# A change to a kernel

A Trainium2 kernel in raw Bass. Each change is traced through the code before it is run; then its result is given, and at the end why.

## The inputs

From the reference program:

~~~python
D_MODEL = 2048
BATCH = 1
SEQ = 256
DEPTH = 1
HEAD_DIM = 128
SB_HEADS = D_MODEL // (2 * HEAD_DIM)
RET_HEADS = D_MODEL // (2 * HEAD_DIM)
SB_WIDTH = SB_HEADS * HEAD_DIM
RET_WIDTH = RET_HEADS * HEAD_DIM
MIX_WIDTH = SB_WIDTH + RET_WIDTH
IN_WIDTH = 4 * SB_WIDTH + 4 * RET_WIDTH
Q_BLOCK = 128
RET_CHUNK = 128
ROPE_BASE = 10000.0
EPS = 1e-6
DEPTH_2 = 2
N_MEM = 256
SC_WIDTH = 1024
SC_KERNEL = 3
SSD_HEADS = 32
SSD_HEAD_DIM = 64
SSD_WIDTH = SSD_HEADS * SSD_HEAD_DIM
SSD_STATE = 128
SSD_GROUPS = 4
SSD_CONV = 4
SSD_CHUNK = 128
SSD_CONV_DIM = SSD_WIDTH + 2 * SSD_GROUPS * SSD_STATE
DT_MIN = 0.001
DT_MAX = 0.1
MLA_HEADS = 16
MLA_Q_RANK = 768
MLA_KV_RANK = 512
MLA_NOPE = 128
MLA_ROPE = 64
MLA_V = 128
MLA_WIDTH = MLA_HEADS * MLA_V
ROPE_THETA = 10000.0
MEM_HEADS = 4
MEM_HEAD_DIM = 128
MEM_WIDTH = MEM_HEADS * MEM_HEAD_DIM
EVEN_SPLITS = (SC_WIDTH, SC_WIDTH, SC_WIDTH, SC_WIDTH,
               SSD_WIDTH, SSD_CONV_DIM, SSD_HEADS, MEM_WIDTH, MEM_WIDTH)
def setup_inputs(seed=0):
    out = dict(first_inputs(seed))
    for name, value in second_inputs(seed + 1).items():
        if name != "x":
            out[name + "_2"] = value
    return out
def setup_inputs(seed=0):
    import zlib
    import numpy as np
    out = dict(_drawn_inputs(seed))
    spreads = {}
    factors = {'norm_gain': 3.391,
     'sb_q_gain': 8.0,
     'sb_k_gain': 8.0,
     'ret_norm_gain': 7.405,
     'mem_norm_w_2': 8.0,
     'ssd_conv_b_2': 7.192,
     'mem_k0_2': 4.096,
     'mem_v0_2': 3.28,
     'norm1_w_2': 6.436,
     'mla_q_norm_w_2': 8.0,
     'mla_kv_norm_w_2': 8.0,
     'mem_k1_2': 3.47,
     'mem_v1_2': 2.791}
    for name, (base, spread) in spreads.items():
        noise = np.random.default_rng([zlib.crc32(name.encode()), seed]).standard_normal(out[name].shape)
        drawn = base * np.exp(spread * noise) if base else spread * noise
        out[name] = __import__('jax').numpy.asarray(drawn.astype(out[name].dtype))
    for name, factor in factors.items():
        out[name] = (out[name] * factor).astype(out[name].dtype)
    return out
~~~

## The kernel

This version passes the check below. Parts that the changes do not touch are left out, as marked.

~~~python
from contextlib import ExitStack, contextmanager
import numpy as np
import concourse.bass as bass
from concourse import mybir
F32 = mybir.dt.float32
F32R = mybir.dt.float32r
I32 = mybir.dt.int32
ALU = mybir.AluOpType
ACT = mybir.ActivationFunctionType
AX = mybir.AxisListType.X
NP = 128
S = 256
KT = 16
HD = 128
D_MODEL = KT * NP
EPS = 1e-6
# ... lines 17 to 27 left out
def layout(*parts):
    at, found = 0, {}
    for name, n in parts:
        found[name] = at
        at += n
    return found, at
VEC, NVEC = layout(("c", 16), ("norm_gain", 16), ("b_ada", 48), ("ret_gain", 8), ("sb_q_gain", 1), ("sb_k_gain", 1),
                   ("mem_norm", 16), ("norm0", 16), ("norm1", 16), ("final_norm", 16), ("q_norm", 6), ("kv_norm", 4),
                   ("sc_w", 24), ("ssd_w", 96), ("ssd_b", 24), ("ssd_norm", 16), ("ssd_d", 16),
                   ("dt_bias", 1), ("a_log", 1))
CON, NCON = layout(("ones", 128), ("ident", 128), ("rot64", 128), ("dup", 128), ("rotdup", 128), ("mask", 384),
                   ("inv_freq", 1))
# ... lines 40 to 46 stand in the diff
ANGLE, C_SQ, C_RS, C_H, ROPE_T = 36, 34, 44, 46, 68
NTILE = 81
BA, BB, BC, BD = range(4)
class Gemm:
    def __init__(self, kt, blocks, src, x, cols=512, ready=None):
        self.chunks, self.blocks, self.src, self.x, self.cols, self.ready = kt // 2, blocks, src, x, cols, ready
        self.body = 1
# ... lines 54 to 58 left out
class Link:
    def __init__(self, eng, sem):
        self.eng, self.sem, self.n = eng, sem, 0
    def __call__(self, ins):
        self.n += 1
        ins.then_inc(self.sem, 1)
        self.eng.wait_ge(self.sem, self.n)
def at(start, n):
    return slice(start, start + n) if isinstance(start, int) else bass.ds(start, n)
@contextmanager
def turns(eng, n):
    if n == 1:
        yield 0
    else:
        with eng.Fori(0, n) as i:
            yield i
def rows2(w, row, col, cols):
    return w[at(row, 2 * NP), at(col, cols)].rearrange("(k p) n -> p k n", p=NP)
def columns(w, col0, cols=512):
    def src(block, chunk):
        return rows2(w, 2 * NP * chunk, col0 + block * cols, cols)
    return src
def build(nc, io):
    with ExitStack() as ctx:
        top = [-(-nc.sbuf_base // 64) * 64]
        def sb(name, shape, dt=F32, place=None):
            size = 4
            for n in shape[1:]:
                size *= n
            if place is None:
                place = top[0]
                top[0] += -(-size // 32) * 32
            assert place + size <= nc.sbuf_usable_end, name
            return nc.alloc_sbuf_tensor_at(name, shape, dt, offset=place)
        def sem(name):
            return ctx.enter_context(nc.semaphore(name))
        raw = sb("raw", [NP, SLOTS, 2, 512])
        w_hi = sb("w_hi", [NP, SLOTS, 2, 512], F32R)
        w_lo = sb("w_lo", [NP, SLOTS, 2, 512], F32R)
        xT = sb("xT", [NP, KT, S])
        kv_place = top[0]
        memkv = sb("memkv", [NP, 16, S])
        hA = sb("hA", [NP, KT, S], F32R)
        lA = sb("lA", [NP, KT, S], F32R)
        p_place = top[0]
        P = sb("P", [NP, NTILE, S])
        W = sb("W", [NP, 2048])
        vec = sb("vec", [NP, NVEC])
# ... lines 107 to 121 stand in the diff
        cqL = sb("cqL", [NP, 6, S], F32R, place=in_p(ZC + 6))
        kvH = sb("kvH", [NP, 4, S], F32R, place=kv_place)
        kvL = sb("kvL", [NP, 4, S], F32R, place=kv_place + 4 * S * 4)
        pos_i = sb("pos_i", [NP, S], I32, place=in_p(ANGLE + 6))
        psG = ctx.enter_context(nc.psum_tensor("psG", [NP, 2 * SETS, 512], F32))
        psH = ctx.enter_context(nc.psum_tensor("psH", [NP, 4, 512], F32))
        def V(name, i=0, n=1):
            return vec[:, at(VEC[name] + i, n)]
        def C(name, n=NP, rows=slice(0, NP)):
            return con[rows, CON[name]:CON[name] + n]
        def C1(name, n=NP):
            return con1[:, CON1[name]:CON1[name] + n]
        def tiles(t, n=1):
            return P[:, at(t, n), :].rearrange("p t s -> p (t s)")
        ones, ident = C("ones"), C("ident")
        raw_loaded = [sem(f"raw_loaded{i}") for i in range(SLOTS)]
# ... lines 138 to 149 stand in the diff
            "cv_acc cv_tap cv_e cv_s cv_done xt xd_done "
            "ss_G ss_gm ss_cb ss_arg ss_exp ss_M ss_y ss_o yb_e yb_y yb_sq yb_ss yb_rs yb_done "
            "ma_s ma_mx ma_p ma_pn ma_t ma_pt ma_o ma_y sc_cv sc_tap sc_e sc_done f2_e f2_y f2_ya f2_hi f2_lo "
            "rp_red rp_tab rk_rot rk_done rq_rot rq_done cn_sq cn_ss cn_rs cn_h cn_hi cn_lo "
            "ml_s ml_mx ml_p ml_pn ml_t ml_pt ml_o ml_y zc_e zc_done f3_y f3_hi f3_lo fin_sq fin_ss fin_rs fin_y"
        ).split()}
        def from_a(k):
            return hA[:, k, :], lA[:, k, :]
        def norm_ready(n):
            return lambda chunk: (q["nm_lo"], 16 * n + 2 * chunk + 2)
        def mem_src(block, chunk):
            return rows2(io["mem_w"], block * (KT * NP) + 2 * NP * chunk, 0, 512)
        h1 = dict(x=from_a, ready=norm_ready(1))
        G_MEM = Gemm(KT, 4, mem_src, from_a, ready=norm_ready(0))
        G_SBQK = Gemm(KT, 4, columns(io["w_in"], 0), **h1)
        G_SBV = Gemm(KT, 2, columns(io["w_in"], 2048), **h1)
        G_RTQK = Gemm(KT, 4, columns(io["w_in"], 4096), **h1)
        G_RTV = Gemm(KT, 2, columns(io["w_in"], 6144), **h1)
        G_SBZ = Gemm(KT, 2, columns(io["w_in"], 3072), **h1)
        G_RTZ = Gemm(KT, 2, columns(io["w_in"], 7168), **h1)
        G_OUT = Gemm(KT, 4, columns(io["w_out"], 0), from_a, ready=lambda c: (q["f1_lo"], c // 2 + 1))
        h2 = dict(x=from_a, ready=norm_ready(2))
        G_DT = Gemm(KT, 1, columns(io["w_in0"], 9216, NP), cols=NP, **h2)
        G_X0 = Gemm(KT, 2, columns(io["w_in0"], 6144), **h2)
        G_X1 = Gemm(KT, 4, columns(io["w_in0"], 7168), **h2)
        G_SZ0 = Gemm(KT, 2, columns(io["w_in0"], 4096), **h2)
        G_SZ1 = Gemm(KT, 2, columns(io["w_in0"], 5120), **h2)
        G_M = Gemm(KT, 2, columns(io["w_in0"], 9248), **h2)
        G_CZ = Gemm(KT, 2, columns(io["w_in0"], 3072), **h2)
        G_CV = Gemm(KT, 2, columns(io["w_in0"], 2048), **h2)
        G_CC = Gemm(KT, 2, columns(io["w_in0"], 1024), **h2)
        G_CB = Gemm(KT, 2, columns(io["w_in0"], 0), **h2)
        def from_ab(k):
            return from_a(k) if k < KT else (hB[:, k - KT, :], lB[:, k - KT, :])
        G_OUT0 = Gemm(28, 4, columns(io["w_out0"], 0), from_ab,
# ... lines 185 to 200 left out
        for before, g in zip(ORDER, ORDER[1:]):
            g.c0, g.b0 = before.c0 + before.blocks * before.chunks, before.b0 + before.blocks
        def landed(eng, g, blocks=None):
            eng.wait_ge(evacuated, g.b0 + (g.blocks if blocks is None else blocks) + SETS)
        def set_of(g, bb):
            return SETS * ((g.b0 + bb) % SETS)
        def load_weights(sp, g):
            with turns(sp, g.bodies) as i:
                for bb in range(g.body):
                    for c in range(g.chunks):
                        n = g.c0 + bb * g.chunks + c
                        per = g.body * g.chunks
                        src = g.src(i * g.body + bb, c)
                        sp.wait_ge(lo_ready, i * per + (n + 1))
# ... lines 215 to 229 left out
        def run_split(eng, split, g, hook=None, then=None, evacuate=None):
            per = g.body * g.chunks
            same = then is not None and then.cols == g.cols
            def turn(i, last):
                for bb in range(g.body):
# ... lines 235 to 243 left out
                    if evacuate:
                        done = g.c0 + (bb + 1) * g.chunks
                        eng.wait_ge(chunk_used, i * per + (done + CREDIT))
# ... lines 247 to 252 left out
        def run_products(pe, g, hook=None):
            per = g.body * g.chunks
            with turns(pe, g.bodies) as i:
                for bb in range(g.body):
                    bank = set_of(g, bb)
                    pe.wait_ge(evacuated, i * g.body + (g.b0 + bb + 1))
                    for c in range(g.chunks):
                        n = g.c0 + bb * g.chunks + c
                        s = n % SLOTS
                        if g.ready:
                            pe.wait_ge(*g.ready(c))
                        pe.wait_ge(lo_ready, i * per + (n + 1 + CREDIT))
                        for kk in range(2):
                            k = 2 * c + kk
                            x_hi, x_lo = g.x(k)
                            for f in range(g.cols // NP):
                                hi, lo = (w[:, s, kk, f * NP:f * NP + NP] for w in (w_hi, w_lo))
                                out = psG[:, bank + f // 2, (f % 2) * S:(f % 2 + 1) * S]
                                end = k == 2 * g.chunks - 1 and (f % 2 == 1 or f == g.cols // NP - 1)
                                nc.tensor.matmul(out, hi, x_hi, start=k == 0 and f % 2 == 0, stop=False)
                                nc.tensor.matmul(out, hi, x_lo, start=False, stop=False)
                                last = nc.tensor.matmul(out, lo, x_hi, start=False, stop=end)
                            if kk == 1:
                                last.then_inc(chunk_used, 1)
                            if hook:
                                hook(i, bb, k)
        def copy_out(tile0, per_block=4, last=None):
            def evacuate(block, bank):
                n = per_block
                out = P[:, at(tile0 + block * n, n), :]
                src = psG[:, bank:bank + 2, :].rearrange("p b (h s) -> p (b h) s", h=2)[:, 0:n, :]
                return nc.scalar.activation(out, src, ACT.Copy)
            return evacuate
        sb_a, sb_qk, sb_vt, sb_z = W[:, 0:1024], W[:, 1024:2048], work1[:, 0:512], work1[:, 512:1280]
        sb_sp, sb_v = work1[:, 1280:2048], work1[:, 1280:1792]
        rt_a, rt_qk, rt_vt, rt_at, rt_d, rt_v = sb_a, sb_qk, sb_vt, sb_z, sb_sp, sb_v
        GATED1 = [(SBQ, SBZ), (SBQ + 4, SBZ + 4), (RTQ, RTZ), (RTQ + 4, RTZ + 4)]
        ss_g, ss_d = W[:, 0:384], W[:, 384:1920].rearrange("p (j s) -> p j s", j=4)
        xdt = tiles(XDT, 16).rearrange("p (b c) -> p b c", b=2)
# ... lines 292 to 297 stand in the diff
            return P[:, SCB:SCB + 2, :] if n < MEM_HEADS else W[:, 512:1024].rearrange("p (b s) -> p b s", b=2)
        def mem_pt(n):
            return P[:, SCB + 2:SCB + 4, :] if n < MEM_HEADS else W[:, 1024:1536].rearrange("p (b s) -> p b s", b=2)
        def mem_tiles(n):
            layer, h = divmod(n, MEM_HEADS)
            return 8 * layer + h, 8 * layer + 4 + h, MQ + h
        def ml_z(k):
            return W[:, 512 + 384 * k:896 + 384 * k]
        def ml_pt(k):
            return W[:, 1280 + 384 * k:1664 + 384 * k]
        def q_tile(n):
            return QT + 3 * (n // 2) + n % 2
        block = ctx.enter_context(nc.Block())
        @block.sync
        def _(sp):
# ... lines 313 to 320 stand in the diff
                sp.dma_start(out[:, 4 * g:4 * g + 4, :], P[:, 4 * g:4 * g + 4, :]).then_inc(stored, 16)
# ... lines 322 to 343 stand in the diff
            pool.wait_ge(q["sb_y"], 4 + 1)
            pool.wait_ge(loaded["con1"], 16)
            landed(pool, G_RTV)
            cos2 = C1("cos", S).unsqueeze(1).broadcast_to([NP, 2, S])
            with turns(pool, 4) as i:
                pool.wait_ge(q["rt_y"], i + 1)
                nc.gpsimd.tensor_copy(rt_v, tiles(i * 2 + RTV, 2)).then_inc(q["rt_v"], 1)
                for part, t in enumerate((RTQ, RTK)):
                    nc.gpsimd.tensor_tensor(rt_a[:, part * 512:part * 512 + 512].rearrange("p (h s) -> p h s", h=2),
                                            P[:, at(i * 2 + t, 2), :], cos2, ALU.mult).then_inc(q["rt_t0"], 1)
            landed(pool, G_OUT0)
            pool.dma_start(pos_i[:, :], io["pos"]).then_inc(loaded["pos"], 16)
            pool.dma_start(C("mask", 384), io["mask_odd"]).then_inc(loaded["mask_odd"], 16)
        @block.scalar
        def _(act):
            f = nc.scalar.activation
# ... lines 360 to 377 stand in the diff
                    if shift is None:
                        f(hA[:, t, :], norm_h(t), ACT.Copy).then_inc(q["nm_hi"], 1)
                    else:
                        f(hA[:, t, :], norm_h(t), ACT.Identity, bias=shift[:, t:t + 1]).then_inc(q["nm_hi"], 1)
            def norm_root(dst, src, width, name, value):
                link(f(dst, src, ACT.Ln, scale=1.0 / width, bias=EPS))
                f(dst, dst, ACT.Exp, scale=-0.5).then_inc(q[name], value)
            def first(g):
                split_first(act, split_hi, g)
# ... lines 387 to 405 stand in the diff
                    act.wait_ge(q["sb_y"], n + 1)
                    f(sb_a[:, 0:512], tiles(n * 2 + SBQ, 2), ACT.Square).then_inc(q["sb_sq"], 1)
                    f(sb_a[:, 512:1024], tiles(n * 2 + SBK, 2), ACT.Square).then_inc(q["sb_sq"], 1)
                if p == 3:
                    act.wait_ge(q["sb_ssq"], n + 1)
                    f(sb_a.rearrange("p (b s) -> p b s", b=2), psH[:, BB:BC + 1, :], ACT.Ln, scale=1.0 / HD,
                      bias=EPS).then_inc(q["sb_ln"], 1)
                    act.wait_ge(q["sb_ln"], n + 1)
                    f(sb_a, sb_a, ACT.Exp, scale=-0.5).then_inc(q["sb_rs"], 1)
                if p == 9:
                    act.wait_ge(q["sb_az"], n + 1)
                    f(sb_sp, sb_sp, ACT.Exp, scale=-1.0).then_inc(q["sb_e"], 1)
                    act.wait_ge(q["sb_e"], n + 1)
                    f(sb_sp, sb_sp, ACT.Ln, bias=1.0).then_inc(q["sb_l"], 1)
                if p == 14:
                    act.wait_ge(q["sb_arg"], n + 1)
                    f(sb_z, sb_z, ACT.Exp).then_inc(q["sb_w"], 1)
            run(G_RTQK, sb_hook, then=G_RTV, evacuate=copy_out(RTQ))
            run(G_RTV, then=G_SBZ, evacuate=copy_out(RTV))
            landed(act, G_RTV)
            act.wait_ge(loaded["con1"], 16)
            def rt_hook(n, p):
                if p == 3:
                    act.wait_ge(q["rt_rot"], n + 1)
                    for h in range(2):
                        f(rt_d[:, h * 384:h * 384 + 384], C1("rel", 384), ACT.Exp,
                          scale=con1[:, CON1["log_gamma"] + 2 * n + h:CON1["log_gamma"] + 2 * n + h + 1]).then_inc(q["rt_D"], 1)
                if p == 11:
                    act.wait_ge(q["rt_xc"], n + 1)
                    f(rt_a[:, 512:1024], rt_a[:, 0:512], ACT.Square).then_inc(q["rt_sq"], 1)
                if p == 13:
                    act.wait_ge(q["rt_var"], n + 1)
                    f(rt_a[:, 512:1024], psH[:, BD, :], ACT.Ln, scale=1.0 / HD, bias=EPS).then_inc(q["rt_ln"], 1)
                    act.wait_ge(q["rt_ln"], n + 1)
                    f(rt_a[:, 512:1024], rt_a[:, 512:1024], ACT.Exp, scale=-0.5).then_inc(q["rt_rs"], 1)
# ... lines 441 to 445 left out
            for g in range(4):
                if g >= 2:
                    act.wait_ge(q["f1_y"], g - 1)
                f(gate_buf(g), tiles(GATED1[g][1], 4), ACT.Exp, scale=-1.0).then_inc(q["f1_e"], 1)
# ... lines 450 to 458 left out
            def dt_hook(bb, p):
                if bb == 0 and p == 3:
# ... lines 461 to 463 left out
                    f(P[0:32, DTP + 1, :], P[0:32, DTP + 1, :], ACT.Ln, bias=1.0).then_inc(q["dt_ln"], 1)
            def conv_hook(v, p):
                if p == 0:
                    act.wait_ge(evacuated, v + (G_X0.b0 + 1 + SETS))
                    act.wait_ge(q["cv_done"], v + 1)
                    for j in range(4):
                        f(P[:, CONV_ACC + j, :], P[:, at(v * 4 + (XS + j), 1), :], ACT.Identity,
                          scale=vec[:, at(v * 16 + (VEC["ssd_w"] + 4 * j + 3), 1)],
                          bias=vec[:, at(v * 4 + (VEC["ssd_b"] + j), 1)]).then_inc(q["cv_acc"], 1)
                if p == 7:
                    act.wait_ge(q["cv_tap"], v * 12 + 12)
                    f(tiles(CONV_E, 4), tiles(CONV_ACC, 4), ACT.Exp, scale=-1.0).then_inc(q["cv_e"], 1)
# ... lines 476 to 480 left out
            def ssd_hook(g, p):
                for half, base in ((0, 0), (1, 7)):
                    n, h0 = 2 * g + half, 8 * g + 4 * half
                    if p == base + 2:
# ... lines 485 to 488 left out
                        for j in range(4):
                            f(ss_d[:, j, 128:256], psH[:, BB + j // 2, (j % 2) * S + 128:(j % 2) * S + 256], ACT.Exp,
                              bias=P[:, SCOL, 64 + h0 + j:65 + h0 + j])
                        diagonal = ss_d.rearrange("p j (c s) -> p j c s", c=3)[:, :, 0::2, :]
                        f(diagonal, diagonal, ACT.Exp).then_inc(q["ss_exp"], 1)
# ... lines 494 to 497 left out
            def yb_hook(g, p):
                if p == 0:
                    act.wait_ge(q["yb_done"], g + 1)
                    f(W[:, 0:1024], tiles(SSZ + 4 * g, 4), ACT.Exp, scale=-1.0).then_inc(q["yb_e"], 1)
                if p == 7:
                    act.wait_ge(q["yb_y"], g + 1)
                    f(W[:, 1024:2048], tiles(XS + 4 * g, 4), ACT.Square).then_inc(q["yb_sq"], 1)
# ... lines 505 to 507 left out
            def mem_hook(n, scores, probs_t, p, at_exp, at_copy):
                if p == at_exp:
                    act.wait_ge(q["ma_mx"], n + 1)
                    for b in range(2):
                        ins = f(mem_p(n)[:, b, :], scores[:, b * S:b * S + S], ACT.Exp, scale=MEM_SCALE,
                                bias=col[:, 4 + b:5 + b], accum_out=col[:, 6 + b:7 + b])
# ... lines 514 to 524 left out
            def sc_hook(v, p):
                if p == 0:
# ... lines 527 to 529 left out
                    for j in range(4):
                        t = 4 * v + j
                        f(W[:, j * S:j * S + S], P[:, SCV + t, :], ACT.Identity,
                          scale=V("sc_w", 3 * t + 2)).then_inc(q["sc_tap"], 1)
                    f(W[:, 1024:2048], tiles(SCZ + 4 * v, 4), ACT.Exp, scale=-1.0).then_inc(q["sc_e"], 1)
# ... lines 535 to 538 left out
            f(W[:, 0:1024], tiles(MZ, 4), ACT.Exp, scale=-1.0).then_inc(q["f2_e"], 1)
# ... lines 540 to 548 left out
            def table_hook(bb, p):
                if bb == 1 and p == 1:
                    act.wait_ge(q["rp_red"], 1)
                    f(W[:, S:2 * S], P[:, ANGLE, :], ACT.Sin)
                    f(W[:, 0:S], P[:, ANGLE + 1, :], ACT.Sin).then_inc(q["rp_tab"], 1)
# ... lines 554 to 558 left out
            def c_norm_hook(bb, p):
                if bb == 0 and p == 0:
                    landed(act, G_C2)
                    f(tiles(C_SQ, 10), tiles(CT, 10), ACT.Square).then_inc(q["cn_sq"], 1)
# ... lines 563 to 577 left out
            def mla_hook(n, j):
# ... lines 579 to 581 left out
                if j == 2 and n < MLA_HEADS:
                    act.wait_ge(q["ml_mx"], n + 1)
                    c = 8 + 4 * (n % 2)
                    f(ml_z(n % 2)[:, 0:128], ml_z(n % 2)[:, 0:128], ACT.Exp, scale=MLA_SCALE,
                      bias=col[:, c:c + 1], accum_out=col[:, c + 2:c + 3])
                    f(ml_z(n % 2)[:, 128:384], ml_z(n % 2)[:, 128:384], ACT.Exp, scale=MLA_SCALE,
                      bias=col[:, c + 1:c + 2], accum_out=col[:, c + 3:c + 4]).then_inc(q["ml_p"], 1)
            def z_exp(b):
# ... lines 590 to 592 left out
                f(zc_e, tiles(ZC + 4 * b, 4), ACT.Exp, scale=-1.0).then_inc(q["zc_e"], 1)
# ... lines 594 to 604 left out
            f(zc_e, tiles(MZ, 4), ACT.Exp, scale=-1.0).then_inc(q["zc_e"], 1)
# ... lines 606 to 612 left out
            for g in range(4):
                landed(act, G_OUT1, g + 1)
                f(tiles(KVT + 4 * g, 4).rearrange("p (t s) -> p t s", t=4), xT[:, 4 * g:4 * g + 4, :],
                  ACT.Square).then_inc(q["fin_sq"], 1)
            act.wait_ge(q["fin_ss"], 1)
            norm_root(W[:, 0:S], psH[:, BA, 0:S], D_MODEL, "fin_rs", 1)
        @block.vector
        def _(dve):
# ... lines 621 to 626 stand in the diff
                dve.wait_ge(q["nm_rs"], n + 1)
                for t in range(KT + 2):
# ... lines 629 to 635 stand in the diff
                        dve.wait_ge(q["nm_hi"], 16 * n + u + 1)
                        if shift is None:
                            v.tensor_tensor(lA[:, u, :], norm_h(u), hA[:, u, :], ALU.subtract).then_inc(q["nm_lo"], 1)
                        else:
                            v.scalar_tensor_tensor(out=lA[:, u, :], in0=norm_h(u), scalar=shift[:, u:u + 1],
                                                   in1=hA[:, u, :], op0=ALU.add, op1=ALU.subtract)\
                             .then_inc(q["nm_lo"], 1)
            def first(g):
                split_first(dve, split_lo, g)
            def run(g, hook=None, then=None, evacuate=None):
                run_split(dve, split_lo, g, hook, then, evacuate)
            def silu_factor(e, z):
                link(v.tensor_scalar(e, e, 1.0, None, ALU.add))
                link(v.reciprocal(e, e))
                link(v.tensor_tensor(e, z, e, ALU.mult))
            def add_to_residual(gate=None):
                def evacuate(b, bank):
                    for j in range(4):
                        out, src = xT[:, at(b * 4 + j, 1), :], psG[:, bank + j // 2, (j % 2) * S:(j % 2 + 1) * S]
                        out = out.rearrange("p t s -> p (t s)")
                        if gate is None:
                            ins = v.tensor_tensor(out, src, out, ALU.add)
                        else:
                            ins = v.scalar_tensor_tensor(out=out, in0=src, scalar=gate[:, at(b * 4 + j, 1)], in1=out,
                                                         op0=ALU.mult, op1=ALU.add)
# ... lines 661 to 682 stand in the diff
            def heads(x, n):
                return x.rearrange("p (h s) -> p h s", h=n)
            def sb_hook(i, bb, p):
                n = i * 2 + bb
                if p == 4:
                    dve.wait_ge(q["sb_ssq"], n + 1)
                    v.tensor_copy(sb_vt, psH[:, BA, :])
                if p == 5:
# ... lines 691 to 693 left out
                    v.scalar_tensor_tensor(out=sb_qk[:, 512:1024], in0=tiles(n * 2 + SBK, 2), scalar=V("sb_k_gain"),
                                           in1=sb_a[:, 512:1024], op0=ALU.mult, op1=ALU.mult).then_inc(q["sb_qk"], 1)
                if p == 8:
                    dve.wait_ge(q["sb_z"], n + 1)
                    v.tensor_tensor(heads(sb_z, 2), psH[:, BB:BC + 1, 0:384], strict2, ALU.add).then_inc(q["sb_zs"], 1)
                    dve.wait_ge(q["sb_zs"], n + 1)
                    v.scalar_tensor_tensor(out=sb_sp, in0=sb_z, scalar=-1.0, in1=sb_z, op0=ALU.mult, op1=ALU.max).then_inc(q["sb_az"], 1)
                if p == 11:
                    dve.wait_ge(q["sb_l"], n + 1)
                    v.scalar_tensor_tensor(out=sb_sp, in0=sb_z, scalar=0.0, in1=sb_sp, op0=ALU.max, op1=ALU.add)\
                     .then_inc(q["sb_sp"], 1)
                if p == 13:
                    dve.wait_ge(q["sb_S"], n + 1)
                    v.tensor_tensor(heads(sb_z, 2), heads(sb_z, 2), psH[:, BA:BD + 1:3, 0:384], ALU.add)\
                     .then_inc(q["sb_arg"], 1)
                if p == 15:
                    dve.wait_ge(q["sb_o"], n + 1)
                    v.tensor_scalar(tiles(n * 2 + SBQ, 2), psH[:, BB, :], 1.0, None, ALU.mult).then_inc(q["sb_y"], 1)
            run(G_RTQK, sb_hook, then=G_RTV)
# ... lines 713 to 715 left out
            def rt_hook(n, p):
                if p == 3:
                    dve.wait_ge(q["rt_rot"], n + 1)
                    v.tensor_tensor(heads(rt_qk[:, 0:512], 2), heads(psH[:, BA, :], 2), sin2, ALU.mult)
# ... lines 720 to 724 left out
                    v.tensor_tensor(rt_qk, rt_qk, rt_a, ALU.add).then_inc(q["rt_qk"], 1)
# ... lines 726 to 731 left out
                if p == 9:
                    dve.wait_ge(q["rt_o"], n + 1)
                    v.tensor_copy(rt_a[:, 0:512], psH[:, BB, :]).then_inc(q["rt_os"], 1)
                if p == 11:
                    dve.wait_ge(q["rt_mu"], n + 1)
                    dve.wait_ge(q["rt_os"], n + 1)
                    v.scalar_tensor_tensor(out=rt_a[:, 0:512], in0=psH[:, BC, :], scalar=-1.0 / HD,
                                           in1=rt_a[:, 0:512], op0=ALU.mult, op1=ALU.add).then_inc(q["rt_xc"], 1)
# ... lines 740 to 766 left out
            def dt_hook(bb, p):
# ... lines 768 to 777 left out
                        link(v.tensor_tensor_scan(cum[:, c * NP:c * NP + NP], C("ones", NP, slice(0, 32)),
                                                  da[:, c * NP:c * NP + NP], 0.0, ALU.mult, ALU.add))
                    v.tensor_scalar(e[:, 0:NP], cum[:, 0:NP], cum[:, NP - 1:NP], -1.0, ALU.subtract, ALU.mult)\
                     .then_inc(q["dt_cum"], 1)
                if bb == 0 and p == 11:
                    dve.wait_ge(q["dt_T"], 1)
                    v.tensor_copy(P[:, SCOL, 0:160], psH[:, BA, 0:160]).then_inc(q["dt_col"], 1)
            def conv_hook(n, p):
                if p in (1, 3, 5):
# ... lines 787 to 791 left out
                    for j in range(4):
                        acc = P[:, CONV_ACC + j, tap:S]
                        src = P[:, at(n * 4 + (XS + j), 1), 0:S - tap].rearrange("p t s -> p (t s)")
                        v.scalar_tensor_tensor(out=acc, in0=src, scalar=V("ssd_w", n * 16 + (4 * j + 3 - tap)), in1=acc,
                                               op0=ALU.mult, op1=ALU.add).then_inc(q["cv_tap"], 1)
                if p == 8:
                    e, acc = tiles(CONV_E, 4), tiles(CONV_ACC, 4)
                    dve.wait_ge(q["cv_e"], n + 1)
                    v.tensor_scalar(e, e, 1.0, None, ALU.add).then_inc(q["cv_s"], 1)
# ... lines 801 to 817 left out
            def ssd_hook(g, p):
                if p == 1:
                    dve.wait_ge(q["ss_G"], g + 1)
                    v.tensor_tensor(ss_g, psH[:, BA, 0:384], C("mask", 384), ALU.mult).then_inc(q["ss_gm"], 1)
# ... lines 822 to 851 left out
            def yb_hook(g, p):
                y = tiles(XS + 4 * g, 4)
                if p == 2:
                    dve.wait_ge(q["yb_e"], g + 1)
                    silu_factor(W[:, 0:1024], tiles(SSZ + 4 * g, 4))
                    v.tensor_tensor(y, y, W[:, 0:1024], ALU.mult).then_inc(q["yb_y"], 1)
# ... lines 858 to 865 left out
            def mem_hook(n, p, at_max, at_norm, at_out):
# ... lines 867 to 878 left out
                if p == at_out:
                    dve.wait_ge(q["ma_o"], n + 1)
                    v.tensor_copy(P[:, qt, :], psH[:, BB, 0:S]).then_inc(q["ma_y"], 1)
# ... lines 882 to 887 left out
            def sc_hook(n, p):
# ... lines 889 to 900 left out
                if p == 6:
# ... lines 902 to 904 left out
                    v.tensor_tensor(z, W[:, 0:1024], W[:, 1024:2048], ALU.mult).then_inc(q["sc_done"], 1)
# ... lines 906 to 928 left out
            def angle_hook(bb, p):
                r, r4, t = (P[:, ANGLE + i, :] for i in range(3))
                if bb == 0 and p == 1:
                    dve.wait_ge(loaded["pos"], 16)
# ... lines 933 to 947 left out
            def c_norm_hook(bb, p):
# ... lines 949 to 951 left out
                if p % 2 == 0 and 1 <= (t := bb * 8 + p // 2 - 3) <= 10:
                    gain = V("q_norm", t - 1) if t <= 6 else V("kv_norm", t - 7)
# ... lines 954 to 968 left out
            def rope_hook(u, bb, p):
                if u == 0 and bb == 0 and p == 1:
# ... lines 971 to 973 left out
                    v.tensor_tensor(P[:, KR, :], t_cos, t_sin, ALU.add).then_inc(q["rk_done"], 1)
                if p == 3:
# ... lines 976 to 980 left out
                    v.tensor_tensor(x, t_cos, t_sin, ALU.add).then_inc(q["rq_done"], 1)
# ... lines 982 to 987 left out
            dve.wait_ge(loaded["mask_odd"], 16)
            def mla_hook(n, j):
# ... lines 990 to 1005 left out
                if j == 3 and n >= 1:
                    dve.wait_ge(q["ml_o"], n)
                    v.tensor_copy(P[:, q_tile(n - 1), :], psH[:, BD, S:2 * S]).then_inc(q["ml_y"], 1)
# ... lines 1009 to 1044 left out
            silu_factor(zc_e, tiles(MZ, 4))
            v.tensor_tensor(tiles(MQ, 4), tiles(MQ, 4), zc_e, ALU.mult).then_inc(q["f3_y"], 1)
            lo_3(3)
            lo_3(4)
            run(G_OUT1, evacuate=add_to_residual())
            dve.wait_ge(q["fin_rs"], 1)
            for t in range(KT):
                v.scalar_tensor_tensor(out=P[:, t, :], in0=xT[:, t, :], scalar=V("final_norm", t), in1=W[:, 0:S],
                                       op0=ALU.mult, op1=ALU.mult).then_inc(q["fin_y"], 1)
        @block.tensor
# ... lines 1055 to 1062 stand in the diff
            def sum_squares(n):
                for g in range(4):
# ... lines 1065 to 1104 stand in the diff
                n = i * 2 + bb
                if p == 2:
                    pe.wait_ge(q["sb_sq"], n * 2 + 2)
                    pe.wait_ge(q["sb_y"], n + 1)
                    mm(psH[:, BB, :], ones, sb_a[:, 0:512], start=True, stop=True)
                    mm(psH[:, BC, :], ones, sb_a[:, 512:1024], start=True, stop=True)
                    pe.wait_ge(q["sb_v"], n + 1)
                    for j in range(4):
                        ins = turn(psH[:, BA, j * NP:j * NP + NP], sb_v[:, j * NP:j * NP + NP])
                    ins.then_inc(q["sb_ssq"], 1)
                if p == 7:
                    pe.wait_ge(q["sb_qk"], n + 1)
                    for h in range(2):
                        qn, kn = sb_qk[:, h * S:h * S + S], sb_qk[:, 512 + h * S:512 + h * S + S]
                        mm(psH[:, BB + h, 0:S], kn[:, H0], qn, start=True, stop=True)
                        ins = mm(psH[:, BB + h, S:384], kn[:, H1], qn[:, H1], start=True, stop=True)
                    ins.then_inc(q["sb_z"], 1)
                if p == 12:
                    pe.wait_ge(q["sb_sp"], n + 1)
                    for h, bank in ((0, BA), (1, BD)):
                        sp = sb_sp[:, h * 384:h * 384 + 384]
                        mm(psH[:, bank, 0:384], C1("neg_tri"), sp, start=True, stop=False)
                        ins = mm(psH[:, bank, H1], C1("neg_ones"), sp[:, S:384], start=False, stop=True)
                    ins.then_inc(q["sb_S"], 1)
                if p == 15:
                    pe.wait_ge(q["sb_w"], n + 1)
                    for h in range(2):
                        w = sb_z[:, h * 384:h * 384 + 384]
                        mm(psH[:, BB, h * S:h * S + S], sb_vt[:, h * S:h * S + NP], w[:, 0:S], start=True, stop=False)
                        ins = mm(psH[:, BB, h * S + NP:h * S + S], sb_vt[:, h * S + NP:h * S + S], w[:, S:384],
                                 start=False, stop=True)
                    ins.then_inc(q["sb_o"], 1)
            run_products(pe, G_RTQK, sb_hook)
            run_products(pe, G_RTV)
            landed(pe, G_RTV)
            pe.wait_ge(q["sb_y"], 4 + 1)
            def rt_hook(n, p):
# ... lines 1142 to 1165 left out
                if p == 10:
                    pe.wait_ge(q["rt_os"], n + 1)
                    mm(psH[:, BC, :], ones, rt_a[:, 0:512], start=True, stop=True).then_inc(q["rt_mu"], 1)
                if p == 12:
                    pe.wait_ge(q["rt_sq"], n + 1)
                    mm(psH[:, BD, :], ones, rt_a[:, 512:1024], start=True, stop=True).then_inc(q["rt_var"], 1)
# ... lines 1172 to 1200 left out
            def ssd_hook(g, p):
                if p == 0:
# ... lines 1203 to 1206 left out
                    mm(psH[:, BA, S:384], B[:, H1], Cm[:, H1], start=True, stop=True).then_inc(q["ss_G"], 1)
# ... lines 1208 to 1304 left out
            def mla_hook(n, j):
                if j == 0 and n < MLA_HEADS:
# ... lines 1307 to 1319 left out
                    mm(psH[:, bank, NP:384], qr[:, H1], kr, start=False, stop=True).then_inc(q["ml_s"], 1)
# ... lines 1321 to 1346 left out
def constants():
# ... lines 1348 to 1364 left out
    con1 = {
# ... lines 1366 to 1379 left out
def kernel(**inputs):
# ... lines 1381 to 1400 left out
    con, con1, mask_odd = constants()
# ... lines 1402 to 1410 left out
    given, io = {}, {}
    for name, x in arrays.items():
        x = np.ascontiguousarray(x)
        given["in_" + name] = x
        io[name] = nc.dram_tensor("in_" + name, x.shape, mybir.dt.from_np(x.dtype), kind="ExternalInput").ap()
    io["out"] = nc.dram_tensor("out_0", (KT * NP, S), F32, kind="ExternalOutput").ap()
# ... lines 1417 to 1419 left out
~~~

## The check

Each version is built for the chip and then run in the instruction-level simulator with its race detector on. The run must end, and the outputs must be finite and agree with the reference within bounds. A version can fail by a data race, a semaphore race, a deadlock, NaN or inf, wrong values, a read of memory that it has not written, or a refusal by the build. The simulator fills memory that was never written with NaN and refuses most reads of bytes that still belong to an earlier tile. The race detector takes semaphore waits and drains, with what follows from them, as order. Queue order serves between TensorE's matmuls and transposes, except in the row-tile case below; on another engine it does not order a compute instruction's write after an earlier compute instruction's read, whatever the distance. It also counts as data races, when nothing orders them, two engines on one PSUM bank and 32-partition quadrant, reads included; two matmuls from different row tiles of one tiling mode into one bank and quadrant; and two Pool instructions in which different Q7 cores both read or both write the same 16 partitions, the cores being counted from each operand's start partition. A wait on an engine's compute instruction covers its earlier compute instructions. Most reads of SBUF or PSUM bytes last written under another tensor's name are refused, padding included.

## Change 1, to the kernel above

~~~diff
--- before.py
+++ after.py
@@ -40,7 +40,8 @@
 CON1, NCON1 = layout(("neg_tri", 128), ("neg_ones", 128), ("rot128", 128), ("strict", 384), ("rel", 384),
                      ("cos", 256), ("sin", 256), ("log_gamma", 8))
 SBQ, SBK, SBV, SBZ, RTQ, RTK, RTV, RTZ = (8 * i for i in range(8))
-ADA_RING, FIRST_CON, FIRST_WORK = 16, 64, 72
+ADA_SUM, ADA_RING, FIRST_CON, FIRST_WORK = 16, 32, 64, 72
+ADA_SLOTS = 4
 SCB, SCC, SCV, SCZ, SSZ, XS, SSB, SSC, MQ, MZ = 0, 8, 16, 24, 32, 48, 64, 68, 72, 76
 XDT, CUM, DTP, CONV_ACC, CONV_E, SCOL = 0, 16, 20, 24, 28, 80
 QT, KVT, CT, ZC, KR = 0, 24, 24, 56, 80
@@ -107,15 +108,15 @@
         con = sb("con", [NP, NCON])
         mod = sb("mod", [NP, 48])
         gs = sb("gs", [NP, KT])
-        silc = sb("silc", [NP, 2, KT])
+        silc = sb("silc", [NP, KT])
         col = sb("col", [NP, 24])
         def in_p(tile):
             return p_place + tile * S * 4
         mem_raw = P[:, 0:KT, :]
-        ada_ring = sb("ada_ring", [NP, 8, 4, 512], place=in_p(ADA_RING))
+        ada_sum = sb("ada_sum", [NP, 2, D_MODEL], place=in_p(ADA_SUM))
+        ada_ring = sb("ada_ring", [NP, ADA_SLOTS, D_MODEL], place=in_p(ADA_RING))
         con1 = sb("con1", [NP, NCON1], place=in_p(FIRST_CON))
         work1 = sb("work1", [NP, 2048], place=in_p(FIRST_WORK))
-        gate_ring = [work1[:, :].rearrange("p (k n) -> p k n", k=4), W[:, :].rearrange("p (k n) -> p k n", k=4)]
         hB = sb("hB", [NP, 12, S], F32R, place=in_p(0))
         lB = sb("lB", [NP, 12, S], F32R, place=in_p(12))
         cqH = sb("cqH", [NP, 6, S], F32R, place=in_p(ZC))
@@ -138,12 +139,11 @@
         hi_ready, lo_ready, chunk_used, evacuated = sem("hi_ready"), sem("lo_ready"), sem("chunk_used"), sem("evacuated")
         CREDIT = SLOTS
         loaded = {n: sem("loaded_" + n) for n in ("mem", "x", "vec", "con", "con1", "pos", "mask_odd")}
-        ada_loaded = [sem(f"ada_loaded{i}") for i in range(8)]
-        gate_loaded = [sem(f"gate_loaded{i}") for i in range(2)]
-        ada_used, gate_used, stored = sem("ada_used"), sem("gate_used"), sem("stored")
+        ada_loaded = [sem(f"ada_loaded{i}") for i in range(ADA_SLOTS)]
+        ada_used, stored = sem("ada_used"), sem("stored")
         act_step, dve_step = sem("act_step"), sem("dve_step")
         q = {n: sem(n) for n in (
-            "silc_e silc_ready nm_sq nm_ss nm_ln nm_rs nm_h nm_hi nm_lo gs_ready mod_read "
+            "silc_e ada_zero ada_cols gate_zero gate_cols nm_sq nm_ss nm_ln nm_rs nm_h nm_hi nm_lo gs_ready mod_read "
             "sb_v sb_sq sb_ssq sb_ln sb_rs sb_qk sb_z sb_zs sb_az sb_e sb_l sb_sp sb_S sb_arg sb_w sb_o sb_y "
             "rt_v rt_t0 rt_rot rt_s rt_qk rt_D rt_z rt_at rt_o rt_os rt_mu rt_xc rt_sq rt_var rt_ln rt_rs rt_y "
             "f1_e f1_y f1_hi f1_lo dt_abs dt_ln dt_cum dt_T dt_col "
@@ -292,6 +292,12 @@
         zc_e = memkv[:, 0:4, :].rearrange("p t s -> p (t s)")
         def gate_buf(g):
             return W[:, (g % 2) * 1024:(g % 2) * 1024 + 1024]
+        def norm_squares(n, g):
+            return (work1 if n == 1 else W)[:, (g % 2) * 1024:(g % 2) * 1024 + 1024]
+        def norm_root_of(n):
+            return W[:, S:2 * S] if n == 1 else W[:, 0:S]
+        def norm_bank(n):
+            return BB if n == 1 else BA
         def norm_h(t):
             return W[:, 1024 + t % 4 * S:1024 + t % 4 * S + S]
         def mem_p(n):
@@ -313,8 +319,11 @@
             sp.dma_start(vec[:, :], io["vec"]).then_inc(loaded["vec"], 16)
             sp.dma_start(mem_raw, io["memT"].rearrange("(t p) s -> p t s", p=NP)).then_inc(loaded["mem"], 16)
             sp.dma_start(con[:, :], io["con"]).then_inc(loaded["con"], 16)
+            sp.dma_start(xT[:, :, :], io["xT"].rearrange("(t p) s -> p t s", p=NP)).then_inc(loaded["x"], 16)
             for g in ORDER:
                 load_weights(sp, g)
+                if g is G_MEM:
+                    sp.dma_start(con1[:, :], io["con1"]).then_inc(loaded["con1"], 16)
             out = io["out"].rearrange("(t p) s -> p t s", p=NP)
             for g in range(4):
                 sp.wait_ge(q["fin_y"], 4 * g + 4)
@@ -322,22 +331,19 @@
             sp.wait_ge(stored, 64)
         @block.gpsimd
         def _(pool):
-            def ada_src(block, m):
-                return io["w_ada"][512 * m:512 * m + 512, at(512 * block, 512)].rearrange("(k p) n -> p k n", p=NP)
-            with turns(pool, 4) as i:
-                for s in range(8):
-                    pool.wait_ge(ada_used, i * 8 + (s + 1))
-                    pool.dma_start(ada_ring[:, s], ada_src(i * 2 + s // 4, s % 4)).then_inc(ada_loaded[s], 16)
-            pool.dma_start(xT[:, :, :], io["xT"].rearrange("(t p) s -> p t s", p=NP)).then_inc(loaded["x"], 16)
-            pool.wait_ge(ada_used, 32 + 8)
-            pool.dma_start(con1[:, :], io["con1"]).then_inc(loaded["con1"], 16)
-            pool.wait_ge(q["nm_lo"], 32)
-            with turns(pool, 4) as i:
-                for m in range(4):
-                    pool.wait_ge(gate_used, i * 4 + (m + 1))
-                    pool.dma_start(gate_ring[m % 2], ada_src(i + 8, m)).then_inc(gate_loaded[m % 2], 16)
+            def ada_chunk(k, part, slot):
+                src = io["w_ada"][at(NP * k, NP), D_MODEL * part:D_MODEL * part + D_MODEL]
+                pool.dma_start(ada_ring[:, slot], src).then_inc(ada_loaded[slot], 16)
+            nc.gpsimd.memset(ada_sum[:, :, :], 0.0).then_inc(q["ada_zero"], 1)
+            with turns(pool, 2 * KT // ADA_SLOTS) as i:
+                for s in range(ADA_SLOTS):
+                    pool.wait_ge(ada_used, i * ADA_SLOTS + (s + 1))
+                    ada_chunk(i * (ADA_SLOTS // 2) + s // 2, s % 2, s)
+            with turns(pool, KT // ADA_SLOTS) as i:
+                for s in range(ADA_SLOTS):
+                    pool.wait_ge(ada_used, i * ADA_SLOTS + (2 * KT + s + 1))
+                    ada_chunk(i * ADA_SLOTS + s, 2, s)
             landed(pool, G_SBV)
-            pool.wait_ge(gate_used, 16 + 2)
             with turns(pool, 4) as i:
                 pool.wait_ge(q["sb_y"], i + 1)
                 nc.gpsimd.tensor_copy(sb_v, tiles(i * 2 + SBV, 2)).then_inc(q["sb_v"], 1)
@@ -360,18 +366,19 @@
             link = Link(act, act_step)
             act.sem_inc(evacuated, SETS)
             def norm(n, src, ready):
-                if n:
+                if n >= 2:
                     act.wait_ge(q["nm_lo"], 16 * n)
                 for g in range(4):
                     ready(g)
                     if g >= 2:
                         act.wait_ge(q["nm_ss"], 4 * n + g - 1)
-                    f(W[:, (g % 2) * 1024:(g % 2) * 1024 + 1024].rearrange("p (t s) -> p t s", t=4),
-                      src[:, 4 * g:4 * g + 4, :], ACT.Square).then_inc(q["nm_sq"], 1)
+                    f(norm_squares(n, g).rearrange("p (t s) -> p t s", t=4), src[:, 4 * g:4 * g + 4, :], ACT.Square)\
+                     .then_inc(q["nm_sq"], 1)
                 act.wait_ge(q["nm_ss"], 4 * n + 4)
-                f(W[:, 0:S], psH[:, BA, 0:S], ACT.Ln, scale=1.0 / D_MODEL, bias=EPS).then_inc(q["nm_ln"], 1)
+                f(norm_root_of(n), psH[:, norm_bank(n), 0:S], ACT.Ln, scale=1.0 / D_MODEL, bias=EPS)\
+                 .then_inc(q["nm_ln"], 1)
                 act.wait_ge(q["nm_ln"], n + 1)
-                f(W[:, 0:S], W[:, 0:S], ACT.Exp, scale=-0.5).then_inc(q["nm_rs"], 1)
+                f(norm_root_of(n), norm_root_of(n), ACT.Exp, scale=-0.5).then_inc(q["nm_rs"], 1)
             def norm_hi(n, shift=None):
                 for t in range(KT):
                     act.wait_ge(q["nm_h"], 16 * n + t + 1)
@@ -387,19 +394,18 @@
             def run(g, hook=None, then=None, evacuate=None):
                 run_split(act, split_hi, g, hook, then, evacuate)
             act.wait_ge(loaded["vec"], 16)
-            f(silc[:, 0, :], V("c", 0, 16), ACT.Exp, scale=-1.0).then_inc(q["silc_e"], 1)
+            f(silc[:, :], V("c", 0, 16), ACT.Exp, scale=-1.0).then_inc(q["silc_e"], 1)
             norm(0, mem_raw, lambda g: act.wait_ge(loaded["mem"], 16))
+            norm(1, xT, lambda g: act.wait_ge(loaded["x"], 16))
             first(G_MEM)
             norm_hi(0)
             run(G_MEM, evacuate=lambda b, bank: f(
                 memkv[:, at(b * 4, 4), :], psG[:, bank:bank + 2, :].rearrange("p b (h s) -> p (b h) s", h=2), ACT.Copy))
             first(G_SBQK)
-            norm(1, xT, lambda g: act.wait_ge(loaded["x"], 16))
             norm_hi(1, mod)
             run(G_SBQK, then=G_SBV, evacuate=copy_out(SBQ))
             run(G_SBV, then=G_RTQK, evacuate=copy_out(SBV))
             landed(act, G_SBV)
-            act.wait_ge(gate_used, 16 + 2)
             def sb_hook(i, bb, p):
                 n = i * 2 + bb
                 if p == 0:
@@ -621,6 +627,7 @@
             v = nc.vector
             link = Link(dve, dve_step)
             dve.sem_inc(lo_ready, CREDIT)
+            dve.sem_inc(ada_used, ADA_SLOTS)
             for name in ("sb_y", "rt_y", "cv_done", "yb_done"):
                 dve.sem_inc(q[name], 1)
             def norm(n, src, gain, shift=None):
@@ -629,7 +636,7 @@
                     if t < KT:
                         if t >= 4:
                             dve.wait_ge(q["nm_lo"], 16 * n + t - 3)
-                        v.scalar_tensor_tensor(out=norm_h(t), in0=src[:, t, :], scalar=gain[:, t:t + 1], in1=W[:, 0:S],
+                        v.scalar_tensor_tensor(out=norm_h(t), in0=src[:, t, :], scalar=gain[:, t:t + 1], in1=norm_root_of(n),
                                                op0=ALU.mult, op1=ALU.mult).then_inc(q["nm_h"], 1)
                     if t >= 2:
                         u = t - 2
@@ -661,22 +668,43 @@
                     return ins
                 return evacuate
             dve.wait_ge(q["silc_e"], 1)
-            silu_factor(silc[:, 0, :], V("c", 0, 16))
-            v.tensor_copy(silc[:, 1, :], silc[:, 0, :]).then_inc(q["silc_ready"], 1)
+            silu_factor(silc[:, :], V("c", 0, 16))
             link(v.tensor_scalar(col[:, 0:1], V("sb_q_gain"), float(HD) ** -0.5, None, ALU.mult))
             norm(0, mem_raw, V("mem_norm", 0, 16))
+            def ada_add(part, k, slot, load, done):
+                dve.wait_ge(ada_loaded[slot], load)
+                dve.wait_ge(ada_used, done)
+                v.scalar_tensor_tensor(out=ada_sum[:, part, :], in0=ada_ring[:, slot, :], scalar=silc[:, at(k, 1)],
+                                       in1=ada_sum[:, part, :], op0=ALU.mult, op1=ALU.add).then_inc(ada_used, 1)
+            def ada_hook(i, bb, p):
+                if p % 2:
+                    n = 8 * bb + p // 2
+                    ada_add(n % 2, i * 8 + n // 2, n % ADA_SLOTS, i * (16 // ADA_SLOTS * 16) + 16 * (n // ADA_SLOTS + 1),
+                            i * 16 + (n - 1 + ADA_SLOTS))
+            dve.wait_ge(q["ada_zero"], 1)
             first(G_MEM)
-            run(G_MEM)
+            run(G_MEM, ada_hook)
             first(G_SBQK)
-            dve.wait_ge(ada_used, 32 + 8)
+            dve.wait_ge(q["ada_cols"], 1)
             link(v.tensor_tensor(mod[:, 0:32], psH[:, BD, 0:32], V("b_ada", 0, 32), ALU.add))
             link(v.scalar_tensor_tensor(out=gs[:, :], in0=mod[:, 16:32], scalar=1.0, in1=V("norm_gain", 0, 16),
                                         op0=ALU.add, op1=ALU.mult))
+            v.memset(ada_sum[:, 1, :], 0.0).then_inc(q["gate_zero"], 1)
             norm(1, xT, gs, mod)
-            run(G_SBQK, then=G_SBV)
-            dve.wait_ge(gate_used, 16 + 2)
+            dve.wait_ge(q["gate_zero"], 1)
+            def gate_add(n, turn):
+                ada_add(1, turn * 4 + n, n % ADA_SLOTS, turn * (4 // ADA_SLOTS * 16) + 16 * (2 * KT // ADA_SLOTS + n // ADA_SLOTS + 1),
+                        turn * 4 + (2 * KT + n + ADA_SLOTS))
+            def gate_hook_1(i, bb, p):
+                if p % 8 == 7:
+                    gate_add(2 * bb + p // 8, i)
+            def gate_hook_2(i, bb, p):
+                if p % 4 == 3:
+                    gate_add(8 + 4 * bb + p // 4, 0)
+            run(G_SBQK, gate_hook_1, then=G_SBV)
+            run(G_SBV, gate_hook_2, then=G_RTQK)
+            dve.wait_ge(q["gate_cols"], 1)
             link(v.tensor_tensor(mod[:, 32:48], psH[:, BD, 32:48], V("b_ada", 32, 16), ALU.add))
-            run(G_SBV, then=G_RTQK)
             landed(dve, G_SBV)
             dve.wait_ge(loaded["con1"], 16)
             strict2 = C1("strict", 384).unsqueeze(1).broadcast_to([NP, 2, 384])
@@ -1055,8 +1083,6 @@
         def _(pe):
             mm = nc.tensor.matmul
             pe.sem_inc(chunk_used, CREDIT)
-            pe.sem_inc(ada_used, 8)
-            pe.sem_inc(gate_used, 2)
             H0, H1 = slice(0, NP), slice(NP, S)
             def turn(out, x, n=NP):
                 return nc.tensor.transpose(out, x, ident[0:n, 0:n])
@@ -1065,40 +1091,26 @@
                     pe.wait_ge(q["nm_sq"], 4 * n + g + 1)
                     for j in range(4):
                         t = 4 * g + j
-                        ins = mm(psH[:, BA, 0:S], ones, W[:, (g % 2) * 1024 + j * S:(g % 2) * 1024 + j * S + S],
+                        ins = mm(psH[:, norm_bank(n), 0:S], ones, norm_squares(n, g)[:, j * S:j * S + S],
                                  start=t == 0, stop=t == KT - 1)
                     ins.then_inc(q["nm_ss"], 1)
-            def ada_products(chunk_of, column, m):
-                for kk in range(4):
-                    for j in range(4):
-                        ins = mm(psH[:, BD, at(column + j, 1)], chunk_of[:, kk, j * NP:j * NP + NP],
-                                 silc[:, 1, 4 * m + kk:4 * m + kk + 1], start=m == 0 and kk == 0 and j == 0,
-                                 stop=m == 3 and kk == 3 and j == 3)
-                return ins
-            def ada_hook(i, bb, p):
-                if p % 4 == 3:
-                    m = p // 4
-                    s = 4 * bb + m
-                    pe.wait_ge(ada_loaded[s], i * 16 + 16)
-                    ada_products(ada_ring[:, s], (i * 2 + bb) * 4, m).then_inc(ada_used, 1)
+            def ada_columns(parts, column, name):
+                for part in parts:
+                    for t in range(KT):
+                        ins = mm(psH[:, BD, column + t:column + t + 1], ada_sum[:, part, t * NP:t * NP + NP],
+                                 ones[:, 0:1], start=part == parts[0] and t == 0, stop=part == parts[-1] and t == KT - 1)
+                    column += KT
+                ins.then_inc(q[name], 1)
             pe.wait_ge(loaded["con"], 16)
             sum_squares(0)
-            pe.wait_ge(q["silc_ready"], 1)
-            run_products(pe, G_MEM, ada_hook)
-            with turns(pe, 2) as i:
-                for bb in range(2):
-                    for m in range(4):
-                        s = 4 * bb + m
-                        pe.wait_ge(ada_loaded[s], i * 16 + 48)
-                        ada_products(ada_ring[:, s], i * 8 + (16 + 4 * bb), m).then_inc(ada_used, 1)
             sum_squares(1)
-            def gate_hook(i, bb, p):
-                if p % 4 == 3:
-                    m = p // 4
-                    pe.wait_ge(gate_loaded[m % 2], (i * 2 + bb) * 32 + 16 * (m // 2 + 1))
-                    ada_products(gate_ring[m % 2], (i * 2 + bb) * 4 + 32, m).then_inc(gate_used, 1)
-            run_products(pe, G_SBQK, gate_hook)
+            run_products(pe, G_MEM)
+            pe.wait_ge(ada_used, 2 * KT + ADA_SLOTS)
+            ada_columns((0, 1), 0, "ada_cols")
+            run_products(pe, G_SBQK)
             run_products(pe, G_SBV)
+            pe.wait_ge(ada_used, 3 * KT + ADA_SLOTS)
+            ada_columns((1,), 2 * KT, "gate_cols")
             landed(pe, G_SBV)
             pe.wait_ge(loaded["con1"], 16)
             def sb_hook(i, bb, p):
~~~

### Trace

1. The diff, hunk by hunk.
- Layout: `ADA_SUM` 16, `ADA_RING` 32, `ADA_SLOTS` 4.
- Buffers: `silc` becomes [128,16]; `ada_sum` is [128,2,2048]; `ada_ring` is [128,4,2048]; `gate_ring` goes.
- Semaphores: four `ada_loaded`, `ada_used`; `gate_used` and `silc_ready` go; `ada_zero`, `ada_cols`, `gate_zero`, `gate_cols` come.
- Norm helpers: norm 1 squares into `work1`, roots into W[256:512], sums in bank BB.
- Sync: loads xT early, and con1 after G_MEM's weights.
- Pool: memset, then 32 + 16 chunk DMAs.
- Scalar: norm(1) moves before `first(G_MEM)`; the `nm_lo` wait holds only from n=2; the `gate_used` wait goes.
- Vector: `ada_add` in hooks of G_MEM, G_SBQK and G_SBV; a memset of part 1; mod[32:48] moves after G_SBV.
- Tensor: `sum_squares(1)` moves before G_MEM; `ada_columns` runs twice into BD.

2. Space. A P tile is 1 KiB. `ada_sum` takes 16 KiB, tiles 16–31. `ada_ring` takes 4 × 8 KiB, tiles 32–63. con1 is 128·3+384·2+256·2+8 = 1672 words, 6688 bytes, tiles 64 to 70.5. `work1` is tiles 72–79 and `mem_raw` tiles 0–15. Nothing overlaps, so con1's DMA no longer needs the ring free, which accounts for the removed pool wait.

3. Do chunk and add numbers agree? Pool chunk m = 4i+s has k = 2i+s//2 = m//2, part m%2, slot m%4. The add in `ada_hook` has n = 8·bb+p//2 at odd p, so 16 per turn of two blocks; the removed hook's `(i * 2 + bb) * 4` shows that G_MEM runs two blocks per turn. Global N = 16i+n has k = 8i+n//2, part n%2, slot n%4.
- N=0 waits for load 16. N=5 (slot 1) waits for 32. N=31 (i=1, n=15) waits for 64+64 = 128, the eighth load of slot 3.
- Pool chunk 0 waits `ada_used` ≥ 1 with 4 credited. Chunk 4 waits for 5, which is add 0 done. Chunk 31 waits for 32, which is 28 adds done, up to add 27 on slot 3.

Each slot has one DMA in flight, so no wait can be met by a different load's partial increments.

4. Are the in-place adds ordered? Add N waits `i * 16 + (n - 1 + ADA_SLOTS)`, so N−1 adds (0 to N−2) are complete. Add N−2 is the last writer of the same part. N=0 waits for 3 and passes on credit; N=2 waits for 5. The first write over Pool's memset is held by `dve.wait_ge(q["ada_zero"], 1)`. Closed.

5. The gate adds. In `gate_hook_1`, p is 7 and 15: n = 0..3 per turn, k = 4·turn+n, 8 adds in all. Load is turn·16+16·9: each slot has had 8 loads, so the ninth is turn 0 and the tenth turn 1. `done` is turn·4+36+n, so all earlier adds are finished, as one shared part needs.
`gate_hook_2` has n = 8..15 over two blocks. n=8 waits for load 16·11, the third gate load of slot 0; n=15 waits for 16·12 and `ada_used` 51. The total reaches 52, which is the tensor engine's `3*KT + ADA_SLOTS`. G_SBV's body line is left out; its static bank choice `set_of(g, bb)` alternates only over bb, which fits a body of two blocks.

6. The reset of part 1. `v.memset(ada_sum[:, 1, :], 0.0)` follows `wait_ge(q["ada_cols"], 1)`, which the last product reading both parts increments. The gate adds wait for `gate_zero`. No overwrite of unread sums remains.

7. ada_sum[p,part,j] sums silc[p,k]·w_ada[128k+p, 2048·part+j] for shift and scale; for the gate, part 1 sums silc[p,k]·w_ada[128k+p, 4096+j]. The product with `ones[:, 0:1]` sums over p into column 16·part+t for shift 0–15 and scale 16–31, and into column 32+t for the gate, 32–47: the old mapping. `start` is set only on each call's first column; by the Trainium skill's PSUM page it clears bits, not data, over the bank, and later columns overwrite where bits are clear. The second call clears the bits of columns 0–31, whose data the vector engine has already read: tensor reaches that call only after the G_SBQK `nm_lo` waits. BD's gate read precedes tensor's p=12 write of BD through `sb_sp`. Closed.

8. Moved norm(1): W and banks. Are squares of norm 0 still being read when W[256:512] is written? Scalar has passed `nm_ss` ≥ 4, so no. Vector's norm_h buffers are W[1024:2048], and root 0 is W[0:256]: disjoint. The squares of norm 1 in `work1` wait on `nm_ss` ≥ 5 and 6 before reuse of each half. Tensor may write BB while scalar reads BA: different banks, allowed by the skill's PSUM page.

9. The dropped `nm_lo` ≥ 16 wait before norm 1: what now guards norm_h and hA? Vector writes norm_h for n=1 only after `ada_cols`, which follows tensor's G_MEM, whose `ready` waits reach `nm_lo` 16. That covers vector's own late reads of norm_h(12..15), and tensor's reads of hA and lA. Scalar writes hA only after `nm_h` ≥ 17. Scalar's earlier reads of norm_h are covered by vector's `nm_hi` waits. Closed by `dve.wait_ge(q["ada_cols"], 1)`.

10. The removed `gate_used` waits before the sb hook protected W and `work1` as ring slots. Scalar's first `sb_a` write follows its `nm_h` wait up to 32, which covers vector's reads of root 1. Pool's write of `sb_v` over the squares in `work1` follows `landed(pool, G_SBV)`, long after tensor's reads of them. Vector's W writes follow `landed(dve, G_SBV)`, reached through tensor's `nm_lo` waits.

11. Aliasing by name. G_SBV evacuates into tiles 16–23 as P while part 1, tiles 24–31, is live: disjoint, and part 0 was last read before `ada_cols`. G_RTQK evacuates tiles 32–47 after tensor passes `ada_used` ≥ 52, so all ring DMAs and reads are done. Tiles 24–31 are evacuated later still. Through G_OUT, the later reads of these tiles are of P's own writes.

12. Can it deadlock? Scalar's norm(1) needs xT, sent by sync before the weights, and tensor's `sum_squares(1)`, which needs only scalar's squares. Vector's norm(0) waits `nm_hi` until scalar has finished norm(1); scalar does not need vector for that. Vector's hooks wait for Pool loads, which wait only on earlier adds. Tensor waits for 36 and 52, both reached inside vector's G_MEM and G_SBV runs; chunks prepared ahead need only G_SBV products that precede `ada_columns`. No cycle.

13. Legality. The add takes fp32 SBUF operands at partition 0 with a [128,1] fp32 scalar, legal on the vector engine. Pool writes SBUF only. The products have N=1 and fp32, write PSUM and stay inside bank BD. No printed line still names `silc_ready`, `gate_used` or `gate_ring`.

14. Weighing. No fault was found. The riskiest new access is vector's reuse of norm_h, with hA and lA, for norm 1 without the old wait; the `ada_cols` wait closes it. What remains is the left-out body of `run_split`, which must call the hook for every p. The forecast is that the version passes.

Verdict before the run: it passes the check (chance of passing: 87 in 100).

### Result

The version passed the check.

## Why change 1 passed

A near version read memory that it had not written, or went out of bounds:

~~~text
RuntimeError: Attempt to read data for sbuf tensor ada_sum_64 (id: 21) accessed memory that's potentially conflicting with
  - P_56 (line 93, 
~~~

From that version to this one:

~~~diff
--- before.py
+++ after.py
@@ -690,9 +690,9 @@
             link(v.scalar_tensor_tensor(out=gs[:, :], in0=mod[:, 16:32], scalar=1.0, in1=V("norm_gain", 0, 16),
                                         op0=ALU.add, op1=ALU.mult))
-            v.memset(ada_sum[:, 0, :], 0.0).then_inc(q["gate_zero"], 1)
+            v.memset(ada_sum[:, 1, :], 0.0).then_inc(q["gate_zero"], 1)
             norm(1, xT, gs, mod)
             dve.wait_ge(q["gate_zero"], 1)
             def gate_add(n, turn):
-                ada_add(0, turn * 4 + n, n % ADA_SLOTS, turn * (4 // ADA_SLOTS * 16) + 16 * (2 * KT // ADA_SLOTS + n // ADA_SLOTS + 1),
+                ada_add(1, turn * 4 + n, n % ADA_SLOTS, turn * (4 // ADA_SLOTS * 16) + 16 * (2 * KT // ADA_SLOTS + n // ADA_SLOTS + 1),
                         turn * 4 + (2 * KT + n + ADA_SLOTS))
             def gate_hook_1(i, bb, p):
@@ -1096,9 +1096,9 @@
                     ins.then_inc(q["nm_ss"], 1)
             def ada_columns(parts, column, name):
-                for part in range(parts):
+                for part in parts:
                     for t in range(KT):
-                        ins = mm(psH[:, BD, column + part * KT + t:column + part * KT + t + 1],
-                                 ada_sum[:, part, t * NP:t * NP + NP], ones[:, 0:1], start=part == 0 and t == 0,
-                                 stop=part == parts - 1 and t == KT - 1)
+                        ins = mm(psH[:, BD, column + t:column + t + 1], ada_sum[:, part, t * NP:t * NP + NP],
+                                 ones[:, 0:1], start=part == parts[0] and t == 0, stop=part == parts[-1] and t == KT - 1)
+                    column += KT
                 ins.then_inc(q[name], 1)
             pe.wait_ge(loaded["con"], 16)
@@ -1107,9 +1107,9 @@
             run_products(pe, G_MEM)
             pe.wait_ge(ada_used, 2 * KT + ADA_SLOTS)
-            ada_columns(2, 0, "ada_cols")
+            ada_columns((0, 1), 0, "ada_cols")
             run_products(pe, G_SBQK)
             run_products(pe, G_SBV)
             pe.wait_ge(ada_used, 3 * KT + ADA_SLOTS)
-            ada_columns(1, 2 * KT, "gate_cols")
+            ada_columns((1,), 2 * KT, "gate_cols")
             landed(pe, G_SBV)
             pe.wait_ge(loaded["con1"], 16)
~~~

The place that could most easily break is the gate sum, which stays live through `run(G_SBV, gate_hook_2, then=G_RTQK)`. Meanwhile the scalar engine evacuates G_SBV with `copy_out(SBV)`. SBV is 16, and two blocks of four tiles fill P tiles 16 to 23. `ada_sum` starts at `in_p(ADA_SUM)`, tile 16, with 8 KiB per part: part 0 is tiles 16 to 23, part 1 is tiles 24 to 31. Tiles 24 to 31 are SBZ, evacuated only by the later G_SBZ.

The line that keeps it right is `ada_add(1, turn * 4 + n, ...)`, with the memset of `ada_sum[:, 1, :]` and `ada_columns((1,), 2 * KT, "gate_cols")`. G_SBQK fills only tiles 0 to 15.

The near version summed the gate in part 0 and read it with `ada_columns(1, 2 * KT, "gate_cols")`. Its message names a read of `ada_sum` conflicting with `P`, which fits evacuated V tiles over part 0. The reader is likely a late gate add or the column products; the message is cut before saying. The deciding rule is the check's: most reads of bytes last written under another tensor's name are refused. On a chip the near version would sum V data into the gate (not run).

The trace in hindsight. The forecast was right. Step 11 decided it: "G_SBV evacuates into tiles 16–23 as P while part 1, tiles 24–31, is live: disjoint", which is what the near version broke. Recounted: 32 shift and scale adds, 16 gate adds and 4 credits give 52; n=15 waits for 51; chunk 31 waits for 32; con1 is 6688 bytes. Step 14 named norm_h as the riskiest access, though the near run failed at step 11's place. Step 5's body of two for G_SBV and every hook call per p rest on the left-out part of `run_split` and on unprinted body settings; the pass settles both for the simulator.

To carry over. When a long-lived accumulator is overlaid on a tile array, list which tiles each evacuation writes between its first write and last read, part by part. A part that was safe for an earlier phase may be the target of the next one.
